# A change to a kernel

A Trainium2 kernel in Tile. Each change is traced through the code before it is run; then its result is given, and at the end why.

## The inputs

From the reference program:

~~~python
D_MODEL = 1024
BATCH = 1
SEQ = 512
DEPTH = 2
GRID_W = 64
CTX_LEN = 256
CONV_WIDTH = 512
CONV_K = 31
N_HEADS = 8
QK_DIM = 64
V_DIM = 2 * QK_DIM
ATTN_WIDTH = N_HEADS * V_DIM
QK_COLS = N_HEADS * 2 * QK_DIM
D_FF = 4 * D_MODEL
ROPE_BASE = 10000.0
N_FREQ_AXIS = QK_DIM // 4
Q_BLOCK = 128
EPS = 1e-6
CONV_OFF = 0
Q_OFF = CONV_OFF + 2 * CONV_WIDTH
K_OFF = Q_OFF + QK_COLS
V_OFF = K_OFF + QK_COLS
GATE_OFF = V_OFF + ATTN_WIDTH
IN_COLS = GATE_OFF + 2 * D_MODEL
kernel_name = "hybrid_conformer_diffattn_dit_block"
_drawn_inputs = setup_inputs
def setup_inputs(seed: int = 0) -> dict:
    key = jax.random.key(seed)
    ks = jax.random.split(key, 26)
    f = jnp.float32
    nrm = lambda k, shape, s: (jax.random.normal(k, shape, f) * s).astype(f)
    return {
        "x": nrm(ks[0], (BATCH, SEQ, D_MODEL), 1.0),
        "c": nrm(ks[1], (BATCH, D_MODEL), 1.0),
        "ctx": nrm(ks[2], (BATCH, CTX_LEN, D_MODEL), 1.0),
        "c_ctx": nrm(ks[3], (D_MODEL,), 1.0),
        "w_ada": nrm(ks[4], (DEPTH, D_MODEL, 6 * D_MODEL), 0.5 * D_MODEL ** -0.5),
        "b_ada": nrm(ks[5], (DEPTH, 6 * D_MODEL), 0.02),
        "norm1_g": 1.0 + nrm(ks[6], (DEPTH, D_MODEL), 0.02),
        "w_in": nrm(ks[7], (DEPTH, D_MODEL, IN_COLS), D_MODEL ** -0.5),
        "b_gate": nrm(ks[8], (DEPTH, 2 * D_MODEL), 0.02),
        "q_norm_g": 1.0 + nrm(ks[9], (DEPTH, QK_DIM), 0.02),
        "k_norm_g": 1.0 + nrm(ks[10], (DEPTH, QK_DIM), 0.02),
        "lam_q": nrm(ks[11], (DEPTH, 2, QK_DIM), 0.1),
        "lam_k": nrm(ks[12], (DEPTH, 2, QK_DIM), 0.1),
        "attn_norm_g": 1.0 + nrm(ks[13], (DEPTH, V_DIM), 0.02),
        "w_dw": nrm(ks[14], (DEPTH, CONV_K, CONV_WIDTH), CONV_K ** -0.5),
        "b_dw": nrm(ks[15], (DEPTH, CONV_WIDTH), 0.02),
        "conv_ln_g": 1.0 + nrm(ks[16], (DEPTH, CONV_WIDTH), 0.02),
        "conv_ln_b": nrm(ks[17], (DEPTH, CONV_WIDTH), 0.02),
        "w_conv_out": nrm(ks[18], (DEPTH, CONV_WIDTH, D_MODEL), CONV_WIDTH ** -0.5),
        "w_attn_out": nrm(ks[19], (DEPTH, ATTN_WIDTH, D_MODEL), ATTN_WIDTH ** -0.5),
        "w_out": nrm(ks[20], (DEPTH, D_MODEL, D_MODEL), D_MODEL ** -0.5),
        "norm2_g": 1.0 + nrm(ks[21], (DEPTH, D_MODEL), 0.02),
        "w_mlp1": nrm(ks[22], (DEPTH, D_MODEL, D_FF), D_MODEL ** -0.5),
        "w_mlp2": nrm(ks[23], (DEPTH, D_FF, D_MODEL), D_FF ** -0.5),
    }
def setup_inputs(seed=0):
    import zlib
    import numpy as np
    out = dict(_drawn_inputs(seed))
    spreads = {}
    factors = {'norm1_g': 8.0,
     'b_gate': 8.0,
     'q_norm_g': 8.0,
     'k_norm_g': 8.0,
     'lam_q': 6.775,
     'lam_k': 5.47,
     'attn_norm_g': 8.0,
     'b_dw': 8.0,
     'conv_ln_g': 8.0,
     'conv_ln_b': 8.0,
     'norm2_g': 4.277}
    for name, (base, spread) in spreads.items():
        noise = np.random.default_rng([zlib.crc32(name.encode()), seed]).standard_normal(out[name].shape)
        drawn = base * np.exp(spread * noise) if base else spread * noise
        out[name] = __import__('jax').numpy.asarray(drawn.astype(out[name].dtype))
    for name, factor in factors.items():
        out[name] = (out[name] * factor).astype(out[name].dtype)
    return out
~~~

## The kernel

This version passes the check below. Parts that the changes do not touch are left out, as marked.

~~~python
import math
from contextlib import ExitStack
import concourse.bass as bass
import concourse.tile as tile
from concourse import mybir
from concourse._compat import with_exitstack
F32 = mybir.dt.float32
F32R = mybir.dt.float32r
AF = mybir.ActivationFunctionType
ALU = mybir.AluOpType
AX = mybir.AxisListType
P = 128
D = 1024
KT = D // P
SEQ = 512
CTX = 256
NT = SEQ + CTX
NTT = NT // P
DEPTH = 2
H = 8
QK = 64
CW = 512
CT = CW // P
TAPS = 31
PAD = TAPS // 2
FF = 4096
EPS = 1e-6
Q_OFF = 2 * CW
K_OFF = Q_OFF + D
V_OFF = K_OFF + D
G_OFF = V_OFF + D
ZW = PAD + SEQ + PAD + CTX + PAD
ZC = PAD + SEQ + PAD
C_ID, C_ONE, C_SGN, C_COS, C_SIN, C_END = 0, 128, 256, 384, 640, 896
R_BADA, R_N1, R_N2, R_BG, R_BDW, R_LNG, R_LNB, R_ANG, R_C, R_CC, R_END = (
    0, 48, 56, 64, 80, 84, 88, 92, 93, 101, 109)
LAT = slice(0, SEQ)
CTXS = slice(SEQ, NT)
def f32(ap):
    return ap.bitcast(F32)
# ... lines 41 to 47 left out
):
    nc = tc.nc
    PSUM = bass.MemoryType.PSUM
    DRAM = bass.MemoryType.DRAM
    cpool = ctx.enter_context(tc.tile_pool(name="cpool", bufs=1))
    lpool = ctx.enter_context(tc.tile_pool(name="lpool", bufs=2))
    wpool = ctx.enter_context(tc.tile_pool(name="wpool", bufs=2))
    hpool = ctx.enter_context(tc.tile_pool(name="hpool", bufs=1))
    spool = ctx.enter_context(tc.tile_pool(name="spool", bufs=2))
    dpool = ctx.enter_context(tc.tile_pool(name="dpool", bufs=1, space=DRAM))
    psA = ctx.enter_context(tc.tile_pool(name="psA", bufs=2, space=PSUM))
    def mm_tile(name):
        return psA.tile([P, 512], F32, tag="mm", name=name)
    def split(hi, lo, src, lo_eng=None):
        nc.scalar.activation(out=hi, in_=src, func=AF.Copy)
        (lo_eng or nc.vector).tensor_tensor(out=lo, in0=src, in1=f32(hi), op=ALU.subtract)
    def raw_slab(src, name):
        r = state["tp"].tile([P, KT, 256], F32, tag="raw", name=name, bufs=state["nraw"])
        nc.sync.dma_start(r, src)
        return r
    def load_slab(src, name, shape=(KT, 256), lo_eng=None):
        r = state["tp"].tile([P, *shape], F32, tag="raw", name=f"r_{name}", bufs=state["nraw"])
        if isinstance(src, (list, tuple)):
            for dst, s in src:
                nc.sync.dma_start(r[:, :, dst], s)
        else:
            state["load"] = nc.sync.dma_start(r, src)
        hi = wpool.tile([P, *shape], F32R, tag="whi", name=f"h_{name}")
        lo = wpool.tile([P, *shape], F32R, tag="wlo", name=f"l_{name}")
        half = shape[0] // 2
        engs = lo_eng if isinstance(lo_eng, tuple) else (lo_eng, lo_eng)
        for k, eng in zip((slice(0, half), slice(half, shape[0])), engs):
            split(hi[:, k], lo[:, k], r[:, k], eng)
        return hi, lo
    def rows(src, col0, ncols):
        return src[:, col0 : col0 + ncols].rearrange("(k p) n -> p k n", p=P)
    def mm3(ps, st, mv, first, last):
        (sh, sl), (mh, ml) = st, mv
        nc.tensor.matmul(ps, sh, mh, start=first, stop=False)
        nc.tensor.matmul(ps, sh, ml, start=False, stop=False)
        nc.tensor.matmul(ps, sl, mh, start=False, stop=last)
    def fm_block(ps, w, m0, a, toks, nk=KT, lo_last=False):
# ... lines 90 to 101 left out
    cst = cpool.tile([P, C_COS], F32, name="cst")
    nc.sync.dma_start(cst, consts[:, :C_COS])
    ident = cst[:, C_ID : C_ID + P]
    ones = cst[:, C_ONE : C_ONE + P]
    mhalf = cpool.tile([P, 8], F32, name="mhalf")
    nc.gpsimd.memset(mhalf, -0.5)
    xs_d = [dpool.tile([P, KT, NT], F32, name=f"xs_d{i}") for i in range(DEPTH)]
    at_d = [dpool.tile([H, P, NT], F32, name=f"at_d{i}") for i in range(DEPTH)]
    rs_d = [dpool.tile([H, SEQ if i == DEPTH - 1 else NT], F32, name=f"rs_d{i}")
            for i in range(DEPTH)]
    state = {}
    both = nc.vector, nc.gpsimd
    first = {}
    def qk_slab(i, h, lo_eng=None):
        return load_slab([(slice(0, P), rows(w_in[i], Q_OFF + h * P, P)),
                          (slice(P, 256), rows(w_in[i], K_OFF + h * P, P))], f"wqk{i}_{h}",
                         lo_eng=lo_eng)
    def v_slab(i, pr, lo_eng=None):
        return load_slab(rows(w_in[i], V_OFF + 256 * pr, 256), f"wv{i}_{pr}", lo_eng=lo_eng)
    def layer_params(i):
        L = {}
        mi = state["mi"]
        sm = state["tp"].tile([P, 512], F32, tag="t2k", bufs=state["nt"], name=f"sm{i}")
        sm = sm[:, : 2 * P].rearrange("p (a b) -> p a b", a=2)
        nc.sync.dma_start(sm, small[i])
        ps = mi(f"smps{i}")
        for j in range(2):
            nc.tensor.transpose(ps[:, j * P : j * P + P], sm[:, j], ident)
        both = lpool.tile([P, 2, P], F32, tag="cols", name=f"cols{i}")
        nc.vector.tensor_copy(both.rearrange("p a b -> p (a b)"), ps[:, : 2 * P])
        cols = L["cols"] = both[:, 0]
        L["wdc"] = both[:, 1]
        tmp = state["tp"].tile([P, 512], F32, tag="t2k", bufs=state["nt"], name=f"lp{i}")
        gr = lpool.tile([P, 2, QK], F32, tag="gr", name=f"gr{i}", bufs=1)
        nc.sync.dma_start(gr[:, 0, :], q_norm_g[i].partition_broadcast(P))
        nc.sync.dma_start(gr[:, 1, :], k_norm_g[i].partition_broadcast(P))
        nc.vector.tensor_scalar(gr[:, 1, :], gr[:, 1, :], 8.0, None, ALU.mult)
        cs = state["tp"].tile([P, 512], F32, tag="t2k", bufs=state["nt"], name=f"cs{i}")
        nc.sync.dma_start(cs, consts[:, C_COS:C_END])
        cosT = cs[:, :256].rearrange("p (t d) -> p t d", t=4)
        sinT = cs[:, 256:].rearrange("p (t d) -> p t d", t=4)
        tC = lpool.tile([P, 4, 2, QK], F32, tag="tC", name=f"tC{i}", bufs=1)
        tS = lpool.tile([P, 4, 2, QK], F32, tag="tS", name=f"tS{i}", bufs=1)
        hq = QK // 2
        for s in range(2):
            nc.vector.tensor_tensor(
                out=tC[:, :, s, :], in0=cosT,
                in1=gr[:, s, :].unsqueeze(1).to_broadcast([P, 4, QK]), op=ALU.mult)
            for a, b in ((0, hq), (hq, 0)):
                nc.vector.tensor_tensor(
                    out=tS[:, :, s, a : a + hq], in0=sinT[:, :, a : a + hq],
                    in1=gr[:, s, b : b + hq].unsqueeze(1).to_broadcast([P, 4, hq]),
                    op=ALU.mult)
        L["gr"], L["tC"], L["tS"] = gr, tC, tS
        lam_init = 0.8 - 0.6 * math.exp(-0.3 * i)
        lq, lk = tmp[0:2, 2 * QK : 3 * QK], tmp[0:2, 3 * QK : 4 * QK]
        nc.sync.dma_start(lq, lam_q[i])
        nc.sync.dma_start(lk, lam_k[i])
        nc.vector.tensor_tensor(out=lq, in0=lq, in1=lk, op=ALU.mult)
        ls = tmp[0:2, 4 * QK : 4 * QK + 1]
        nc.vector.tensor_reduce(out=ls, in_=lq, axis=AX.X, op=ALU.add)
        nc.scalar.activation(out=ls, in_=ls, func=AF.Exp)
        ps = mi(f"lamps{i}")
        nc.tensor.matmul(ps[:, 0:1], cst[0:2, C_SGN : C_SGN + P], ls, start=True, stop=True)
        nlam = lpool.tile([P, 1], F32, tag="nlam", name=f"nlam{i}")
        nc.vector.tensor_scalar(nlam, ps[:, 0:1], -lam_init, None, ALU.add)
        L["nlam"] = nlam
        ag = lpool.tile([P, 1], F32, tag="ag", name=f"ag{i}")
        nc.vector.tensor_scalar(ag, cols[:, R_ANG : R_ANG + 1], 1.0 - lam_init, None, ALU.mult)
        L["ag"] = ag
        L["ad"] = lpool.tile([P, 2, 48], F32, tag="ad", name=f"ad{i}")
        L["A1"] = lpool.tile([P, 2, KT], F32, tag="A1", name=f"A1{i}")
        L["A2"] = lpool.tile([P, 2, KT], F32, tag="A2", name=f"A2{i}")
        return L
    def ada_slab(i, L, s):
        mi = state["mi"]
        r = raw_slab(rows(w_ada[i], 256 * s, 256), f"ada{i}_{s}")
        ps = mi(f"adaps{i}_{s}")
        for k in range(KT):
            j = k % 4
            nc.tensor.matmul(ps[32 * j : 32 * j + 32, :256], cvec[:, k, :], r[:, k, :],
                             start=k < 4, stop=k >= 4, tile_position=(0, 32 * j))
        if state["nt"] == 3:
            sb = state["tp"].tile([P, 512], F32, tag="t2k", bufs=3, name=f"adasb{i}_{s}")[:, :256]
        else:
            sb = spool.tile([P, 512], F32, tag="dg", name=f"adasb{i}_{s}", bufs=1)[:, :256]
        nc.scalar.activation(out=sb, in_=ps[:, :256], func=AF.Copy)
        pc = ps[:, 256:512]
        for m in range(2):
            nc.tensor.transpose(pc[:, m * P : m * P + P], sb[:, m * P : m * P + P], ident)
        ad = L["ad"][:, :, 2 * s : 2 * s + 2]
        for q in range(2):
            nc.vector.tensor_reduce(
                out=ad[:, q], in_=pc.rearrange("p (m j r) -> p m j r", m=2, j=4)[:, :, :, q],
                axis=AX.X, op=ALU.add)
        nc.vector.tensor_tensor(
            out=ad, in0=ad,
            in1=L["cols"][:, R_BADA + 2 * s : R_BADA + 2 * s + 2].unsqueeze(1)
            .to_broadcast([P, 2, 2]),
            op=ALU.add)
    def ada_gain(L, which, ks=slice(0, KT)):
        par, r0, nm = ((1, R_N1, "A1"), (4, R_N2, "A2"))[which]
        for s in range(2):
            nc.vector.scalar_tensor_tensor(
                out=L[nm][:, s, ks], in0=L["ad"][:, s, par * KT + ks.start : par * KT + ks.stop],
                scalar=1.0, in1=L["cols"][:, r0 + ks.start : r0 + ks.stop],
                op0=ALU.add, op1=ALU.mult)
    def rstd_bcast(colsum, n, scale, name):
        ms = spool.tile([P, 8], F32, tag="ms", name=f"ms_{name}")
        nc.vector.tensor_scalar(ms[:, :n], colsum, scale, EPS, ALU.mult, ALU.add)
        nc.gpsimd.tensor_tensor(out=ms[:, :n], in0=ms[:, :n], in1=mhalf[:, :n], op=ALU.pow)
        dg = spool.tile([P, 4, P], F32, tag="dg", name=f"dg_{name}", bufs=1)
        for t in range(n):
            nc.vector.tensor_scalar(dg[:, t, :], ident, ms[:, t : t + 1], None, ALU.mult)
        return dg
    def bcast(ps, dg, n):
        nc.tensor.matmul(ps[:, : n * P], ones, dg[:, :n, :].rearrange("p t d -> p (t d)"),
                         start=True, stop=True)
    def norm_mod(xt, acc, toks, s, A, sh, hh, hl, name):
        mi = state["mi"]
        n = (toks.stop - toks.start) // P
        W = n * P
        ps = mi(f"nc_{name}")
        for t in range(n):
            lo = toks.start + t * P
            nc.tensor.matmul(ps[:, t : t + 1], acc[:, lo : lo + P], ones[:, 0:1],
                             start=True, stop=True)
        dg = rstd_bcast(ps[:, :n], n, 1.0 / D, name)
        rb = mi(f"nb_{name}")
        bcast(rb, dg, n)
        for k in range(KT):
            u = state["xp"].tile([P, 512], F32, tag="u", bufs=3, name=f"nu_{name}_{k}")
# ... lines 234 to 236 left out
            o = u[:, :W] if k % 2 else hh[:, k, toks]
            nc.scalar.activation(out=o, in_=u[:, :W], func=AF.Identity, bias=sh[:, s, k : k + 1])
            if k % 2:
                split(hh[:, k, toks], hl[:, k, toks], u[:, :W], nc.gpsimd)
            else:
                nc.vector.scalar_tensor_tensor(
                    out=hl[:, k, toks], in0=u[:, :W], scalar=sh[:, s, k : k + 1],
                    in1=f32(hh[:, k, toks]), op0=ALU.add, op1=ALU.subtract)
    def sumsq(acc, xt, k, toks, name):
        if k == 0:
            nc.scalar.activation(out=acc[:, toks], in_=xt[:, k, toks], func=AF.Square)
        else:
            sq = state["xp"].tile([P, 512], F32, tag="u", bufs=3, name=f"nsq_{name}_{k}")
            W = toks.stop - toks.start
            nc.scalar.activation(out=sq[:, :W], in_=xt[:, k, toks], func=AF.Square)
            nc.vector.tensor_tensor(out=acc[:, toks], in0=acc[:, toks], in1=sq[:, :W], op=ALU.add)
    xpool = tc.tile_pool(name="xpool0", bufs=1, side="right", reuse_waits="tile")
    xp = xpool.__enter__()
    mpool = tc.tile_pool(name="mi0", bufs=2, space=PSUM)
    mp = mpool.__enter__()
    state["mi"] = lambda name: mp.tile([P, 512], F32, tag="mi", name=name)
    state["tp"], state["nraw"], state["nt"] = xp, 4, 3
    XN = xp.tile([P, KT, NT], F32, tag="XN", name="XN0")
    X = xp.tile([P, KT, NT], F32, tag="X", name="X0")
    stp_ = tc.tile_pool(name="stage", bufs=4, reuse_waits="tile")
    stp = stp_.__enter__()
    xns = [stp.tile([P, D], F32, tag="xn", name=f"xn{t}", bufs=2) for t in range(NTT)]
    xrs = []
    for t in range(NTT):
        xr = stp.tile([P, D], F32, tag="xr", name=f"xr{t}", bufs=4)
        src = x[0, t * P : t * P + P, :] if t < 4 else ctx_in[0, (t - 4) * P : (t - 3) * P, :]
        nc.sync.dma_start(xr, src)
        xrs.append(xr)
        if t == 1:
            L = layer_params(0)
    w_qk = qk_slab(0, 0, nc.gpsimd)
    def flip(dst, src, t, name):
        for h in range(2):
            ps = mm_tile(f"{name}_{h}")
            for k in range(4):
                nc.tensor.transpose(ps[:, k * P : k * P + P],
                                    src[:, (4 * h + k) * P : (4 * h + k + 1) * P], ident)
            o = dst[:, 4 * h : 4 * h + 4, t * P : t * P + P]
            i_ = ps.rearrange("p (k d) -> p k d", k=4)
            if h == 0:
                nc.scalar.activation(out=o, in_=i_, func=AF.Copy)
            else:
                nc.vector.tensor_copy(o, i_)
    rs = xp.tile([P, 8], F32, name="rs")
    for t in range(NTT):
        xn = xns[t]
        nc.scalar.activation(out=xn, in_=xrs[t], func=AF.Square, accum_out=rs[:, t : t + 1])
        r = rs[:, t : t + 1]
        nc.vector.tensor_scalar(r, r, 1.0 / D, EPS, ALU.mult, ALU.add)
        nc.gpsimd.tensor_tensor(out=r, in0=r, in1=mhalf[:, 0:1], op=ALU.pow)
        nc.vector.tensor_scalar(xn, xrs[t], r, None, ALU.mult)
        flip(X, xrs[t], t, f"xT{t}")
        flip(XN, xn, t, f"nT{t}")
    cvec = cpool.tile([P, KT, 32], F32, name="cvec")
    nc.gpsimd.memset(cvec, 0.0)
    sg = xp.tile([P, 16], F32, name="sg")
    nc.scalar.activation(out=sg, in_=L["cols"][:, R_C : R_C + 16], func=AF.Sigmoid)
    for s in range(2):
        nc.vector.tensor_tensor(
            out=cvec[:, :, s], in0=L["cols"][:, R_C + 8 * s : R_C + 8 * s + 8],
            in1=sg[:, 8 * s : 8 * s + 8], op=ALU.mult)
    hh = hpool.tile([P, KT, NT], F32R, tag="hh", name="h1h_0")
    hl = hpool.tile([P, KT, NT], F32R, tag="hl", name="h1l_0")
    ps_qk = [mm_tile(f"qk0_0_{t}") if t < 2 else
             mp.tile([P, 512], F32, tag="q0", name=f"qk0_0_{t}", bufs=4) for t in range(NTT)]
    def qk_part(k):
        for t in range(NTT):
            ts = slice(t * P, t * P + P)
            mm3(ps_qk[t][:, :256], (hh[:, k, ts], hl[:, k, ts]),
                (w_qk[0][:, k, :], w_qk[1][:, k, :]), k == 0, k == KT - 1)
# ... lines 312 to 332 left out
    def turn_tile(name):
        return mp.tile([P, 512], F32, tag="q0", name=name, bufs=4)
    for i in range(DEPTH):
        last = i == DEPTH - 1
# ... lines 337 to 340 left out
        cols = L["cols"]
        wi = w_in[i]
        qpool = tc.tile_pool(name=f"qpool{i}", bufs=2, side="right", reuse_waits="tile")
        qp = qpool.__enter__()
        apool = tc.tile_pool(name=f"apool{i}", bufs=2, reuse_waits="tile")
        ap = apool.__enter__()
        state["tp"], state["nraw"] = ap, 1
        def tp_tile(name):
            return pX.tile([P, 512], F32, tag="tp", name=name)
        def hst(k, t):
            s = slice(t * P, t * P + P)
            return hh[:, k, s], hl[:, k, s]
        zt = [None] * CT
        Z = None
        conv_w = {}
        CONV_NEXT = {("a", 0): ("a", 1), ("a", 1): ("g", 0), ("g", 0): ("g", 1)}
        def conv_load(part, s):
            return load_slab(rows(wi, (CW if part == "g" else 0) + 256 * s, 256), f"wc{part}{i}_{s}")
        def conv_a(s):
            nonlocal Z
            if Z is None:
                Z = qp.tile([P, CT, ZC if last else ZW], F32, tag="qk", name=f"z{i}")
# ... lines 363 to 365 left out
            for m in range(2):
                cc = 2 * s + m
                z = zt[cc] = Z[:, cc]
                for g in groups:
                    W = g.stop - g.start
# ... lines 371 to 377 left out
        def conv_g(s):
            w = conv_w.pop(("g", s), None) or conv_load("g", s)
            for m in range(2):
                cc = 2 * s + m
                for g in groups:
                    W = g.stop - g.start
# ... lines 384 to 386 left out
                    sgt = ap.tile([P, 768], F32, tag="e0", name=f"sg{i}_{cc}_{g.start}", bufs=2)
# ... lines 388 to 393 left out
        wg = {}
        def gate_slab(half, s, lo_eng=None):
            wg[half, s] = load_slab(rows(wi, G_OFF + half * D + 256 * s, 256),
                                    f"wg{i}_{half}_{s}", lo_eng=lo_eng)
        def conv_g1_ahead():
            g = conv_g(1)
            yield next(g)
            gate_slab(1, 0, nc.gpsimd)
            yield from g
            gate_slab(1, 1)
        sqs = [ap.tile([P, 4, QK + 1], F32, tag=f"sqe{n}", name=f"sqe{i}_{n}", bufs=1) for n in range(2)]
# ... lines 405 to 409 left out
        def qk_head(h):
            pre = first.pop("ps") if h == 0 else []
            w = first.pop("w") if h == 0 else qk_slab(i, h, both)
            QA = qp.tile([P, 4 * NT + 2 * nv], F32R, tag="qk", name=f"qk{i}_{h}")
            QH = QA[:, : 4 * NT].rearrange("p (g d) -> p g d", g=4)
            QL = QA[:, 4 * NT :].rearrange("p (g d) -> p g d", g=2)
            R = ap.tile([P, NTT, 4], F32, tag="rqk", name=f"rqk{i}_{h}")
            QKt[h] = QH, QL
            def project(t):
# ... lines 419 to 422 left out
                rw = ap.tile([P, 4, QK], F32, tag="rw", name=f"rw{i}_{h}_{t}", bufs=4)
# ... lines 424 to 432 left out
                d = ap.tile([P, 4, 2, QK], F32, tag="dup", name=f"dup{i}_{h}_{t}", bufs=3)
                if t < 4:
                    a = ap.tile([P, 4, QK], F32, tag="sc", name=f"ra{i}_{h}_{t}", bufs=4)
                    b = ap.tile([P, 4, QK], F32, tag="sc", name=f"rb{i}_{h}_{t}", bufs=4)
# ... lines 437 to 469 left out
            def ctx_keys():
                ps = mm_tile(f"kc{i}_{h}")
                fm_block(ps[:, :CTX], w, P, lambda k: (hh[:, k], hl[:, k]), CTXS)
                kc = ap.tile([P, 4, QK], F32, tag="sc", name=f"kc{i}_{h}", bufs=4)
                kc = kc.rearrange("p g d -> p (g d)")
                nc.scalar.activation(out=kc, in_=ps[:, :CTX], func=AF.Copy)
                return kc
            def ctx_norm(kc):
# ... lines 478 to 480 left out
                rw = ap.tile([P, 4, QK], F32, tag="rw", name=f"rwc{i}_{h}", bufs=4)
# ... lines 482 to 490 left out
                d = ap.tile([P, 4, 2, QK], F32, tag="dup", name=f"dupc{i}_{h}", bufs=3)
# ... lines 492 to 496 left out
            def ctx_turn(d):
                tp = mm_tile(f"kcD{i}_{h}")
                for g in range(4):
                    nc.tensor.transpose(tp[:, g * P : g * P + P],
                                        d[:, g].rearrange("p a d -> p (a d)"), ident)
                tpv = tp.rearrange("p (j m d) -> p m j d", j=2, m=2)
                o = QH[:, 2:4, CTXS].rearrange("p m (j d) -> p m j d", j=2)
                nc.scalar.activation(out=o, in_=tpv, func=AF.Copy)
                nc.vector.tensor_tensor(out=o[QK:], in0=tpv[QK:], in1=f32(o[QK:]),
                                        op=ALU.subtract)
# ... lines 507 to 526 left out
        def with_late(gen):
            old, late[:] = list(late), []
            for c_ in gen:
                yield c_
                if old:
                    old.pop(0)()
                    yield 0.5
            for f_ in old:
                f_()
                yield 0.5
        def v_pair(pr):
            w = first.pop("v") if pr == 0 and "v" in first else v_slab(i, pr, both)
            vh, vl = (ap.tile([P, NTT, 256], F32R, tag=tg, name=f"{tg}{i}_{pr}")
# ... lines 540 to 549 left out
        def attend(h):
            QH, QL = QKt[h]
            vh, vl = Vt[h]
            U = {}
            def scores(t):
# ... lines 555 to 558 left out
                if j == 0:
                    ng = 2 if lat else 1
                    U[u] = dict(
                        nk=nk, kb=kb, gw=nk // ng,
                        wT=[[ap.tile([P, 3, 256], F32R, tag=tg, name=f"{tg}{i}_{h}_{u}_{g}",
                                     bufs=3) for tg in ("wth", "wtl")] for g in range(ng)],
                        es2=ap.tile([P, 2], F32, tag="es2", name=f"es2{i}_{h}_{u}"))
# ... lines 566 to 568 left out
                st = ap.tile([P, 8], F32, tag="st", name=f"st{nm}", bufs=4)
                for m in range(2):
                    S = pS.tile([P, 768], F32, tag="S", name=f"S{nm}_{m}")
# ... lines 572 to 582 left out
                    e = ap.tile([P, 768], F32, tag=f"e{m}", name=f"e{m}{nm}", bufs=2 - m)
# ... lines 584 to 597 left out
            def turn(t):
                u, j = t // 2, t % 2
                wt, gw = W.pop(t), U[u]["gw"]
                js = slice(j * P, j * P + P)
                for g, (th, tl) in enumerate(U[u]["wT"]):
                    tp = tp_tile(f"wT{i}_{h}_{t}_{g}")
                    for q in range(gw):
                        kk = g * gw + q
                        nc.tensor.transpose(tp[:, q * P : q * P + P],
                                            wt[:, kk * P : kk * P + P], ident)
                    split(th[:, :gw, js], tl[:, :gw, js],
                          tp[:, : gw * P].rearrange("p (q d) -> p q d", q=gw))
            def values(u):
                d = U[u]
                nk, kb, gw = d["nk"], d["kb"], d["gw"]
                av = pX.tile([P, 512], F32, tag="av", name=f"av{i}_{h}_{u}")
# ... lines 614 to 618 left out
                sq = ap.tile([P, 256], F32, tag="osq", name=f"osq{i}_{h}_{u}", bufs=1)
                nc.scalar.activation(out=sq, in_=av[:, :256], func=AF.Square)
                uo = ap.tile([P, 256], F32, tag="uo", name=f"uo{i}_{h}_{u}")
# ... lines 622 to 624 left out
            def finish(u):
                d = U.pop(u)
                pc = d["av"][:, 256:258]
                for j in range(2):
                    nc.tensor.matmul(pc[:, j : j + 1], d["sq"][:, j * P : j * P + P],
                                     ones[:, 0:1], start=True, stop=True)
                r = rsall[:, h * qt_n + 2 * u : h * qt_n + 2 * u + 2]
                for j in range(2):
                    nc.scalar.activation(out=r[:, j : j + 1], in_=pc[:, j : j + 1],
                                         func=AF.Identity, scale=1.0 / P,
                                         bias=d["es2"][:, j : j + 1])
                nc.gpsimd.tensor_tensor(out=r, in0=r, in1=mhalf[:, :2], op=ALU.pow)
            alone = h == H - 1
            W = {}
# ... lines 639 to 656 left out
        rsall = spool.tile([P, H * qt_n], F32, tag="rsall", name=f"rsall{i}", bufs=1)
        def spill_rstd():
            n = H * qt_n
            ps = mm_tile(f"rsT{i}")
            nc.tensor.transpose(ps[:n, :P], rsall, ident)
            row = spool.tile([P, 4, P], F32, tag="dg", name=f"rst{i}", bufs=1)[:, 0]
            nc.vector.tensor_copy(row[:n], ps[:n, :P])
            nc.sync.dma_start(rs_d[i].rearrange("h (t p) -> (h t) p", p=P), row[:n])
            yield 0.5
        def drain(gen):
            for _ in gen:
                pass
        def chain_(*gens):
            for g in gens:
                yield from g
        def with_carry(gen):
            old, carry[:] = list(carry), []
            for n, cst_ in enumerate(gen):
                yield cst_
                for _ in range(2):
                    if old:
                        c_, f_, a_ = old.pop(0)
                        f_(a_)
                        yield c_
            for c_, f_, a_ in old:
                f_(a_)
                yield c_
        def rest_of(steps):
            for c_, f_, a_ in steps:
                f_(a_)
                yield c_ + 2.0
        def merge(main, fill, ratio):
            due = 0.0
            for cst_ in main:
                due += cst_ * ratio
                while fill is not None and due > 0:
                    try:
                        due -= next(fill)
                    except StopIteration:
                        fill = None
            if fill is not None:
                drain(fill)
        def part(gen, n):
            for _ in range(n):
                c_ = next(gen, None)
                if c_ is None:
                    return
                yield c_
# ... lines 705 to 729 left out
        pspool = tc.tile_pool(name=f"psS{i}", bufs=2, space=PSUM, reuse_waits="tile")
        pS = pspool.__enter__()
        psx = tc.tile_pool(name=f"psX{i}", bufs=1, space=PSUM, reuse_waits="tile")
# ... lines 733 to 762 left out
        gpool = tc.tile_pool(name=f"gpool{i}", bufs=1, reuse_waits="tile")
        gp = gpool.__enter__()
        state["tp"], state["nraw"], state["nt"] = gp, 2, 4
        mcp = tc.tile_pool(name=f"psC{i}", bufs=2, space=PSUM, reuse_waits="tile")
        mc = mcp.__enter__()
        mip = tc.tile_pool(name=f"psM{i}", bufs=4, space=PSUM, reuse_waits="tile")
        mi_ = mip.__enter__()
        state["mi"] = lambda name: mi_.tile([P, 512], F32, tag="mi", name=name)
        def ps_for(g, name):
            if g.start:
                return mc.tile([P, 512], F32, tag="mc", name=name)
            return mm_tile(name)
        def g3(name, dt=F32):
            return gp.tile([P, NT], dt, tag="g3", name=name, bufs=16)
        wdc = L["wdc"]
        CV = nv if last else SEQ + PAD + CTX
        CA = qp.tile([P, CT, CV], F32, tag="qk", name=f"cacc{i}")
# ... lines 780 to 795 left out
        def some_taps(n):
            for _ in range(n):
                next(tap, None)
        branch = [(h, g) for g in groups for h in range(0, H, 512 // (g.stop - g.start))]
        ready = []
        def branch_load(h, g):
            W = g.stop - g.start
            per = 512 // W
            r = gp.tile([P, 512], F32, tag="t2k", bufs=4,
                        name=f"ar{i}_{h}_{g.start}").rearrange("p (h d) -> p h d", h=per)
            nc.sync.dma_start(r, at_d[i][h : h + per, :, g].rearrange("h p d -> p h d"))
            rb = gp.tile([P, 512], F32, tag="ar", bufs=3, name=f"arb{i}_{h}_{g.start}")
# ... lines 808 to 814 left out
        for half, lst in ((1, ga), (0, gc)):
            for s in range(4):
# ... lines 817 to 822 left out
                for m in range(2):
# ... lines 824 to 826 left out
                    for g in groups:
                        W = g.stop - g.start
# ... lines 829 to 837 left out
        CH = qp.tile([P, CT, nv], F32R, tag="qk", name=f"ch{i}")
        def layer_norm():
            bank, vs = {}, {}
            for a0, W, t0 in cgr:
                mu = bank[t0] = state["mi"](f"ln{i}_{t0}")
                tot = gp.tile([P, 512], F32, tag="ar", bufs=3, name=f"tot{i}_{t0}")[:, :W]
# ... lines 844 to 848 left out
                v = vs[t0] = gp.tile([P, 512], F32, tag="t2k", bufs=4, name=f"vs{i}_{t0}")
                for cc in range(CT):
# ... lines 851 to 855 left out
                    else:
                        sq = gp.tile([P, 512], F32, tag="ar", bufs=3, name=f"csq{i}_{t0}_{cc}")
# ... lines 858 to 862 left out
            for a0, W, t0 in cgr:
# ... lines 864 to 867 left out
                dg[t0] = rstd_bcast(pc[:, :n], n, 1.0 / CW, f"cv{i}_{t0}")
            yield
            for a0, W, t0 in cgr:
                rb = bank[t0]
                bcast(rb, dg[t0], W // P)
                for cc in range(CT):
                    dd = ca[cc][:, a0 : a0 + W]
                    g_c = cols[:, R_LNG + cc : R_LNG + cc + 1]
                    b_c = cols[:, R_LNB + cc : R_LNB + cc + 1]
                    nc.vector.scalar_tensor_tensor(out=dd, in0=dd, scalar=g_c, in1=rb[:, :W],
                                                   op0=ALU.mult, op1=ALU.mult)
                    sgt = gp.tile([P, 512], F32, tag="ar", bufs=3, name=f"cs{i}_{t0}_{cc}")
                    nc.scalar.activation(out=sgt[:, :W], in_=dd, func=AF.Sigmoid, bias=b_c)
                    nc.vector.scalar_tensor_tensor(out=dd, in0=dd, scalar=b_c, in1=sgt[:, :W],
                                                   op0=ALU.add, op1=ALU.mult)
                    nc.scalar.activation(out=CH[:, cc, t0 : t0 + W], in_=dd, func=AF.Copy)
        ah, al = hh, hl
        while branch:
            if not ready:
                branch_load(*branch[0])
            (h, g), r = branch.pop(0), ready.pop(0)
            split(ah[:, h : h + r.shape[1], g], al[:, h : h + r.shape[1], g], r)
        for s in range(4):
            w = load_slab(rows(w_attn_out[i], 256 * s, 256), f"wao{i}_{s}")
            if not state.get("ada_done"):
                ada_slab(i, L, 16 + s)
            for g in groups:
                W = g.stop - g.start
# ... lines 896 to 903 left out
            if s == last:
                drain(tap)
                ln = layer_norm()
            if s >= last:
                next(ln, None)
        CL = hpool.tile([P, KT, NT], F32R, tag="hl", name=f"cl{i}")
        for cc in range(CT):
# ... lines 911 to 914 left out
        for s in range(2):
            w = load_slab(w_conv_out[i][:, 512 * s : 512 * s + 512]
                          .rearrange("(k p) n -> p k n", p=P), f"wco{i}_{s}", shape=(CT, 512))
            if not state.get("ada_done"):
                ada_slab(i, L, 20 + 2 * s)
                ada_slab(i, L, 21 + 2 * s)
            for m in range(4):
                mb = 4 * s + m
                for g in groups:
                    W = g.stop - g.start
# ... lines 925 to 930 left out
                for g in groups:
                    rr[g.start] = gp.tile([P, 512], F32, tag="ar", bufs=3,
                                          name=f"mr{i}_{mb}_{g.start}")[:, : g.stop - g.start]
                    nc.vector.tensor_tensor(out=rr[g.start], in0=ga[mb][:, g], in1=gc[mb][:, g],
                                            op=ALU.add)
                mh[mb] = g3(f"mh{i}_{mb}", F32R)
                ml[mb] = g3(f"ml{i}_{mb}", F32R)
                for g in groups:
                    split(mh[mb][:, g], ml[mb][:, g], rr[g.start])
        qpool.__exit__(None, None, None)
        if not state.get("ada_done"):
            ada_gain(L, 1)
        gate1 = L["ad"][:, :, 2 * KT : 3 * KT]
        sh2 = L["ad"][:, :, 3 * KT : 4 * KT]
        gate2 = L["ad"][:, :, 5 * KT : 6 * KT]
        xpool = tc.tile_pool(name=f"xpool{i + 1}", bufs=1, side="right", reuse_waits="tile")
        xp = xpool.__enter__()
        X = xp.tile([P, KT, NT], F32, tag="X", name=f"X{i + 1}")
        acc = xp.tile([P, NT], F32, tag="acc", name=f"acc{i}_2")
        state["xp"] = xp
        for k in range(KT):
            nc.sync.dma_start(X[:, k, :nv], xs_d[i][:, k, :nv])
        def residual(mb, g, ps, gate):
            W = g.stop - g.start
            s = int(g.start >= SEQ)
            nc.vector.scalar_tensor_tensor(
                out=X[:, mb, g], in0=ps[:, :W], scalar=gate[:, s, mb : mb + 1], in1=X[:, mb, g],
                op0=ALU.mult, op1=ALU.add)
        def out_block(w, s, g, m, hidden, gate, nm, stats):
            mb = 2 * s + m
            W = g.stop - g.start
            ps = ps_for(g, f"{nm}_{mb}_{g.start}")
            fm_block(ps[:, :W], w, m * P, hidden, g)
            residual(mb, g, ps, gate)
            if stats:
                sumsq(acc, X, mb, g, f"s{nm}_{g.start}")
        def out_slabs(load, hidden, gate, nm, norm=None, after=None, ahead=()):
            for s in range(2 if norm else 4):
                w = load(s)
                for g in halves if norm else groups:
                    for m in range(2):
                        out_block(w, s, g, m, hidden, gate, nm, norm)
                if after:
                    after(s)
            if norm:
                ws = {s: load(s) for s in (2, 3)}
                for g in halves:
                    for s in (2, 3):
                        for m in range(2):
                            out_block(ws[s], s, g, m, hidden, gate, nm, norm)
                        if g is halves[-1]:
                            if s - 2 < len(ahead):
                                ahead[s - 2]()
                    norm(g)
                if after:
                    after(2)
                    after(3)
        h2h = hpool.tile([P, KT, NT], F32R, tag="hh", name=f"h2h{i}")
        h2l = hpool.tile([P, KT, NT], F32R, tag="hl", name=f"h2l{i}")
        def norm2(g):
            norm_mod(X, acc, g, int(g.start >= SEQ), L["A2"], sh2, h2h, h2l, f"n2_{i}_{g.start}")
        w1 = {}
        def mlp1_slab(cch, s):
            w1[cch, s] = load_slab(rows(w_mlp1[i], 1024 * cch + 256 * s, 256),
                                   f"w1_{i}_{cch}_{s}", lo_eng=nc.gpsimd if not last and cch + s < 2 else None)
        out_slabs(lambda s: load_slab(rows(w_out[i], 256 * s, 256), f"wo{i}_{s}"),
                  lambda k: (mh[k], ml[k]), gate1, f"o{i}", norm2, None,
                  (lambda: mlp1_slab(0, 0), lambda: mlp1_slab(0, 1)))
        if not last:
            Ln = layer_params(i + 1)
            acc = xp.tile([P, NT], F32, tag="acc", name=f"acc{i}_3")
            ada_todo = list(range(24))
            hh = hpool.tile([P, KT, NT], F32R, tag="hh", name=f"h1h_{i + 1}")
            hl = hpool.tile([P, KT, NT], F32R, tag="hl", name=f"h1l_{i + 1}")
        for cch in range(4):
            fh, fl = [None] * KT, [None] * KT
            def hidden(w, mb, m, g):
                W = g.stop - g.start
                ps = ps_for(g, f"f{i}_{cch}_{mb}_{g.start}")
                fm_block(ps[:, :W], w, m * P, lambda k: (h2h[:, k], h2l[:, k]), g)
                r = gp.tile([P, 512], F32, tag="ar", bufs=3, name=f"fr{i}_{cch}_{mb}_{g.start}")
                nc.scalar.activation(out=r[:, :W], in_=ps[:, :W], func=AF.Relu)
                nc.scalar.activation(out=fh[mb][:, g], in_=r[:, :W], func=AF.Square)
                nc.gpsimd.tensor_tensor(out=r[:, :W], in0=r[:, :W], in1=r[:, :W], op=ALU.mult)
                nc.vector.tensor_tensor(out=fl[mb][:, g], in0=r[:, :W], in1=f32(fh[mb][:, g]),
                                        op=ALU.subtract)
            for mb in range(KT):
                fh[mb] = g3(f"fh{i}_{cch}_{mb}", F32R)
                fl[mb] = g3(f"fl{i}_{cch}_{mb}", F32R)
            for s0 in ((0, 2), (2, 3), (3, 4)) if cch == 0 else ((n, n + 1) for n in range(4)):
                for s in range(*s0):
                    if (cch, s) not in w1:
                        mlp1_slab(cch, s)
                ws = {s: w1.pop((cch, s)) for s in range(*s0)}
                for g in halves if cch == 0 and s0[0] == 0 else groups:
                    for s in range(*s0):
                        for m in range(2):
                            hidden(ws[s], 2 * s + m, m, g)
                if not last and ada_todo:
                    for _ in range(*s0):
                        ada_slab(i + 1, Ln, ada_todo.pop(0))
            fin = cch == 3
            if fin and not last:
                ada_gain(Ln, 0)
            def norm1(g):
                if g is CTXS:
                    qk_start()
                norm_mod(X, acc, g, int(g.start >= SEQ), Ln["A1"], Ln["ad"][:, :, 0:KT], hh, hl,
                         f"n1_{i + 1}_{g.start}")
            def qk_start():
                w = first["w"]
                ps = first["ps"] = [(mm_tile if t < 2 else state["mi"])(f"qk{i + 1}_0_{t}")
                                    for t in range(4)]
                for k in range(KT):
                    for t in range(4):
                        ts = slice(t * P, t * P + P)
                        mm3(ps[t][:, :256], (hh[:, k, ts], hl[:, k, ts]),
                            (w[0][:, k, :], w[1][:, k, :]), k == 0, k == KT - 1)
            def after(s):
                if not last and ada_todo:
                    ada_slab(i + 1, Ln, ada_todo.pop(0))
                if fin and not last:
                    nc.sync.dma_start(xs_d[i + 1][:, 2 * s : 2 * s + 2, :],
                                      X[:, 2 * s : 2 * s + 2, :])
                if fin and last:
                    for t in range(4):
                        ps = state["mi"](f"oT{s}_{t}")
                        for m in range(2):
                            nc.tensor.transpose(ps[:, m * P : m * P + P],
                                                X[:, 2 * s + m, t * P : t * P + P], ident)
                        ot = gp.tile([P, 512], F32, tag="t2k", bufs=4, name=f"ot{s}_{t}")
                        if t % 2:
                            nc.scalar.activation(out=ot[:, :256], in_=ps[:, :256], func=AF.Copy)
                        else:
                            nc.vector.tensor_copy(ot[:, :256], ps[:, :256])
                        nc.sync.dma_start(out[0, t * P : t * P + P, 256 * s : 256 * s + 256],
                                          ot[:, :256])
            out_slabs(
                lambda s: load_slab(
                    w_mlp2[i][1024 * cch : 1024 * cch + 1024, 256 * s : 256 * s + 256]
                    .rearrange("(k p) n -> p k n", p=P), f"w2_{i}_{cch}_{s}", lo_eng=None if last else both),
                lambda k: (fh[k], fl[k]), gate2, f"r{i}_{cch}",
                norm1 if fin and not last else None, after,
                (lambda: first.update(w=qk_slab(i + 1, 0, nc.gpsimd)),
                 lambda: first.update(v=v_slab(i + 1, 0, nc.gpsimd))) if fin and not last else ())
        if not last:
            while ada_todo:
                ada_slab(i + 1, Ln, ada_todo.pop(0))
            state["ada_done"] = True
            ada_gain(Ln, 1)
            L = Ln
        for pl in (gpool, xpool):
            pl.__exit__(None, None, None)
        early, turn_tile = (mip, mcp), state["mi"]
    for pl in early:
        pl.__exit__(None, None, None)
_INS = ['x', 'c', 'ctx', 'c_ctx', 'w_ada', 'b_ada', 'norm1_g', 'w_in', 'b_gate', 'q_norm_g',
        'k_norm_g', 'lam_q', 'lam_k', 'attn_norm_g', 'w_dw', 'b_dw', 'conv_ln_g', 'conv_ln_b',
        'w_conv_out', 'w_attn_out', 'w_out', 'norm2_g', 'w_mlp1', 'w_mlp2']
_OUTS = [((1, SEQ, D), 'float32')]
def _constants():
# ... lines 1092 to 1100 left out
    col = (n % 64).astype(np.float32)
    ang = np.concatenate([row[:, None] * inv, col[:, None] * inv], axis=1).astype(np.float32)
    cs, sn = np.cos(ang).astype(np.float32), np.sin(ang).astype(np.float32)
    for t in range(4):
        r = slice(t * P, t * P + P)
        a[:, C_COS + 64 * t : C_COS + 64 * t + 64] = np.concatenate([cs[r], cs[r]], axis=1)
        a[:, C_SIN + 64 * t : C_SIN + 64 * t + 64] = np.concatenate([-sn[r], sn[r]], axis=1)
    a[0, C_SGN : C_SGN + P] = -1.0
    a[1, C_SGN : C_SGN + P] = 1.0
    return a
def _small(g):
    import numpy as np
    a = np.zeros((DEPTH, P, 2, P), np.float32)
    for i in range(DEPTH):
        for r, v in ((R_BADA, g["b_ada"][i]), (R_N1, g["norm1_g"][i]), (R_N2, g["norm2_g"][i]),
                     (R_BG, g["b_gate"][i]), (R_BDW, g["b_dw"][i]), (R_LNG, g["conv_ln_g"][i]),
                     (R_LNB, g["conv_ln_b"][i]), (R_ANG, g["attn_norm_g"][i]),
                     (R_C, g["c"][0]), (R_CC, g["c_ctx"])):
            rows = v.reshape(-1, P)
            a[i, r : r + len(rows), 0] = rows
        a[i, : TAPS * CT, 1] = g["w_dw"][i].reshape(TAPS * CT, P)
    return a
def kernel(**inputs):
    import numpy as _np
# ... lines 1125 to 1133 left out
    for name, a in given.items():
        arrays[f"in_{name}_dram"] = a
        args.append(nc.dram_tensor(f"in_{name}_dram", a.shape, _mybir.dt.from_np(a.dtype), kind="ExternalInput").ap())
    for i, (shape, dtype) in enumerate(_OUTS):
        dt = _mybir.dt.from_np(_np.dtype(dtype))
        args.append(nc.dram_tensor(f"out_{i}_dram", shape, dt, kind="ExternalOutput").ap())
# ... lines 1140 to 1142 left out
    got = tuple(r.results[0][f"out_{i}_dram"] for i in range(len(_OUTS)))
    return got[0]
~~~

## The check

Each version is built for the chip and then run in the instruction-level simulator with its race detector on. The run must end, and the outputs must be finite and agree with the reference within bounds. A version can fail by a data race, a semaphore race, a deadlock, NaN or inf, wrong values, a read of memory that it has not written, or a refusal by the build. The simulator fills memory that was never written with NaN and refuses most reads of bytes that still belong to an earlier tile. Tile gives a tile its slot at its first write; tiles of one tag take their slots in the order in which the code first writes them, while other ready work may be reordered; a deadlock over slots is found when the kernel is built.

## Change 1, to the kernel above

~~~diff
--- before.py
+++ after.py
@@ -199,6 +199,42 @@
             in1=L["cols"][:, R_BADA + 2 * s : R_BADA + 2 * s + 2].unsqueeze(1)
             .to_broadcast([P, 2, 2]),
             op=ALU.add)
+    def ada_rows(i, L):
+        def load(n):
+            r = state["rp"].tile([P, KT // 2, 256], F32, tag="araw", bufs=1, name=f"ar{i}_{n}")
+            nc.sync.dma_start(r, rows(w_ada[i], 256 * (n // 2), 256)[:, 4 * (n % 2) : 4 * (n % 2) + 4])
+            return r
+        r = load(0)
+        for n in range(48):
+            s = n // 2
+            if n % 2 == 0:
+                a = state["tp"].tile([P, 512], F32, tag="t2k", bufs=state["nt"], name=f"adaac{i}_{s}")
+                a = a.rearrange("p (q n) -> p q n", q=2)
+            for j in range(4):
+                k = 4 * (n % 2) + j
+                for q in range(2):
+                    if k == 0:
+                        nc.scalar.activation(out=a[:, q], in_=r[:, j], func=AF.Copy,
+                                             scale=cvec[:, k, q : q + 1])
+                    else:
+                        nc.vector.scalar_tensor_tensor(
+                            out=a[:, q], in0=r[:, j], scalar=cvec[:, k, q : q + 1], in1=a[:, q],
+                            op0=ALU.mult, op1=ALU.add)
+            if n < 47:
+                r = load(n + 1)
+            yield
+            if n % 2:
+                ps = state["mi"](f"adaps{i}_{s}")
+                for m in range(4):
+                    nc.tensor.transpose(ps[:, m * P : m * P + P],
+                                        a[:, m // 2, m % 2 * P : m % 2 * P + P], ident)
+                ad = L["ad"][:, :, 2 * s : 2 * s + 2]
+                nc.vector.tensor_reduce(out=ad, in_=ps.rearrange("p (q m k) -> p q m k", q=2, m=2),
+                                        axis=AX.X, op=ALU.add)
+                nc.vector.tensor_tensor(
+                    out=ad, in0=ad,
+                    in1=L["cols"][:, R_BADA + 2 * s : R_BADA + 2 * s + 2].unsqueeze(1)
+                    .to_broadcast([P, 2, 2]), op=ALU.add)
     def ada_gain(L, which, ks=slice(0, KT)):
         par, r0, nm = ((1, R_N1, "A1"), (4, R_N2, "A2"))[which]
         for s in range(2):
@@ -964,12 +1000,14 @@
             residual(mb, g, ps, gate)
             if stats:
                 sumsq(acc, X, mb, g, f"s{nm}_{g.start}")
-        def out_slabs(load, hidden, gate, nm, norm=None, after=None, ahead=()):
+        def out_slabs(load, hidden, gate, nm, norm=None, after=None, ahead=(), tick=None):
             for s in range(2 if norm else 4):
                 w = load(s)
                 for g in halves if norm else groups:
                     for m in range(2):
                         out_block(w, s, g, m, hidden, gate, nm, norm)
+                        if tick and g is LAT:
+                            tick()
                 if after:
                     after(s)
             if norm:
@@ -992,16 +1030,21 @@
         w1 = {}
         def mlp1_slab(cch, s):
             w1[cch, s] = load_slab(rows(w_mlp1[i], 1024 * cch + 256 * s, 256),
-                                   f"w1_{i}_{cch}_{s}", lo_eng=nc.gpsimd if not last and cch + s < 2 else None)
+                                   f"w1_{i}_{cch}_{s}", lo_eng=None if last else nc.gpsimd)
         out_slabs(lambda s: load_slab(rows(w_out[i], 256 * s, 256), f"wo{i}_{s}"),
                   lambda k: (mh[k], ml[k]), gate1, f"o{i}", norm2, None,
                   (lambda: mlp1_slab(0, 0), lambda: mlp1_slab(0, 1)))
         if not last:
             Ln = layer_params(i + 1)
             acc = xp.tile([P, NT], F32, tag="acc", name=f"acc{i}_3")
-            ada_todo = list(range(24))
+            rpool = tc.tile_pool(name="araw", bufs=1, reuse_waits="tile")
+            state["rp"] = rpool.__enter__()
+            ada_todo = ada_rows(i + 1, Ln)
             hh = hpool.tile([P, KT, NT], F32R, tag="hh", name=f"h1h_{i + 1}")
             hl = hpool.tile([P, KT, NT], F32R, tag="hl", name=f"h1l_{i + 1}")
+        def ada_step():
+            if not last:
+                next(ada_todo, None)
         for cch in range(4):
             fh, fl = [None] * KT, [None] * KT
             def hidden(w, mb, m, g):
@@ -1011,7 +1054,7 @@
                 r = gp.tile([P, 512], F32, tag="ar", bufs=3, name=f"fr{i}_{cch}_{mb}_{g.start}")
                 nc.scalar.activation(out=r[:, :W], in_=ps[:, :W], func=AF.Relu)
                 nc.scalar.activation(out=fh[mb][:, g], in_=r[:, :W], func=AF.Square)
-                nc.gpsimd.tensor_tensor(out=r[:, :W], in0=r[:, :W], in1=r[:, :W], op=ALU.mult)
+                nc.scalar.activation(out=r[:, :W], in_=r[:, :W], func=AF.Square)
                 nc.vector.tensor_tensor(out=fl[mb][:, g], in0=r[:, :W], in1=f32(fh[mb][:, g]),
                                         op=ALU.subtract)
             for mb in range(KT):
@@ -1026,11 +1069,11 @@
                     for s in range(*s0):
                         for m in range(2):
                             hidden(ws[s], 2 * s + m, m, g)
-                if not last and ada_todo:
-                    for _ in range(*s0):
-                        ada_slab(i + 1, Ln, ada_todo.pop(0))
+                            if g is LAT and (s, m) != (3, 1):
+                                ada_step()
             fin = cch == 3
             if fin and not last:
+                drain(ada_todo)
                 ada_gain(Ln, 0)
             def norm1(g):
                 if g is CTXS:
@@ -1047,8 +1090,6 @@
                         mm3(ps[t][:, :256], (hh[:, k, ts], hl[:, k, ts]),
                             (w[0][:, k, :], w[1][:, k, :]), k == 0, k == KT - 1)
             def after(s):
-                if not last and ada_todo:
-                    ada_slab(i + 1, Ln, ada_todo.pop(0))
                 if fin and not last:
                     nc.sync.dma_start(xs_d[i + 1][:, 2 * s : 2 * s + 2, :],
                                       X[:, 2 * s : 2 * s + 2, :])
@@ -1068,14 +1109,13 @@
             out_slabs(
                 lambda s: load_slab(
                     w_mlp2[i][1024 * cch : 1024 * cch + 1024, 256 * s : 256 * s + 256]
-                    .rearrange("(k p) n -> p k n", p=P), f"w2_{i}_{cch}_{s}", lo_eng=None if last else both),
+                    .rearrange("(k p) n -> p k n", p=P), f"w2_{i}_{cch}_{s}", lo_eng=None if last else nc.gpsimd),
                 lambda k: (fh[k], fl[k]), gate2, f"r{i}_{cch}",
-                norm1 if fin and not last else None, after,
+                norm1 if fin and not last else None, after, tick=ada_step, ahead=
                 (lambda: first.update(w=qk_slab(i + 1, 0, nc.gpsimd)),
                  lambda: first.update(v=v_slab(i + 1, 0, nc.gpsimd))) if fin and not last else ())
         if not last:
-            while ada_todo:
-                ada_slab(i + 1, Ln, ada_todo.pop(0))
+            rpool.__exit__(None, None, None)
             state["ada_done"] = True
             ada_gain(Ln, 1)
             L = Ln
~~~

### Trace

1. The hunks in diff order.
   - `ada_rows` is a new generator. It uses pool `state["rp"]` (tag `araw`, bufs=1), tag `t2k` in `state["tp"]`, one `mi` PSUM tile per slab, and `L["ad"]`.
   - `out_slabs` gains `tick`, called after LAT blocks.
   - `mlp1_slab` moves its low-part subtract to GpSimd for the non-last layer.
   - After `layer_params(i + 1)`, pool `araw` opens, `ada_todo` becomes a generator and `ada_step` is defined.
   - `hidden` squares `r` in place on ScalarE instead of GpSimd.
   - The `ada_slab` calls in the MLP loop, in `after` and in the tail go away. `ada_step` and a `drain` before `ada_gain(Ln, 0)` replace them.
   - The `w2` low parts move to GpSimd for the non-last layer, and `rpool` closes before `gpool`.

2. Shapes of the load. `rows(w_ada[i], 256 * (n // 2), 256)` is [128, 8, 256]. The slice `4 * (n % 2)` onward keeps 4 planes, which matches the tile [P, 4, 256]. For n=0 it gives slab 0, k 0..3; for n=1 slab 0, k 4..7; for n=23 slab 11, k 4..7; for n=47 slab 23, k 4..7. Columns end at 256*24 = 6144, the width of `w_ada`. `load(n + 1)` is guarded by `n < 47`, so no load reaches n=48.

3. Is `a` written before it is accumulated? At even n, j=0, k is 0 and ScalarE writes `a[:, q]` for q=0 and q=1, 256 columns each, all 512 of the tile. Every later k is an in-place `scalar_tensor_tensor` with `in1` and `out` the same pattern. At odd n, k runs 4..7, never 0, so the same `a` continues. Every element has a first write before its first read, and Tile orders ACT to DVE.

4. Operands. `cvec[:, k, q : q + 1]` is a [P,1] fp32 SBUF scalar. Columns 0 and 1 of `cvec` are filled by the SiLU products before the layer loop, and the rest by memset. On VectorE, `in0`, `in1` and the scalar all start at partition 0, so the two-quadrant hang described in the Trainium skill's VectorE page does not arise. On ScalarE, the skill's activation page allows the scale to be a per-partition pointer. Here the function is Copy, and the activation-tables page says only that Copy has its own operand handling. A pointer scale is an ordinary form of the instruction, but its acceptance with Copy is not spelled out, so a small doubt stays.

5. The maths of the reduction. `a[p, q, c]` holds the sum over k of `w[k*128+p, 256s+c] * cvec[p,k,q]`. Transpose m takes `a[:, m // 2, m % 2 * P ...]`: m=0 is q0 low, m=1 q0 high, m=2 q1 low, m=3 q1 high. They fill ps columns 0..511, exactly one bank. The view `(q m k)` with q=2, m=2 has k=128. Reducing k leaves [P,2,2] indexed (q, m). `ad` is `[:, :, 2s:2s+2]`, also (q, m), and the bias is broadcast over q as in `ada_slab`. The values equal the old ones up to rounding order. The four transposes do not accumulate onto one another, so bits cleared across the bank lose nothing.

6. When are the sums complete? The reduce for slab s runs on the resume after the yield of odd n. The last is n=47, which finishes on the 49th `next`. Could `ada_gain(Ln, 0)` read an unwritten part of `ad`? `drain(ada_todo)` sits directly before it and runs the generator to its end, whatever number of ticks `halves` produces. If `halves` and `groups` each contain LAT once, ticks are 7+8 per chunk, 45 after three chunks and 52 after the fourth MLP-1 phase, so the drain finds nothing. Any later tick would only call `next(ada_todo, None)` on an exhausted generator. `norm1`, which reads `Ln["ad"]`, and `ada_gain(Ln, 1)` both come later.

7. Slots. `araw` has one: `load(n + 1)` is written in code after all 8 reads of `r` for n, so it waits only for earlier instructions. `a` is held across one yield. In the non-last MLP no other `t2k` tile is requested, since `ot` belongs to the last layer. With 4 slots, slab s reuses that of s-4, whose transposes are already issued. `ps` is allocated and read within a single resume, and `mi` has 4 slots. `qk_start` holds two of these after the drain, as before. No cycle over slots appears in the printed code.

8. Space: 4 KiB is added near the limit, so bytes are needed.
   - cpool 1536+32+1024 = 2592.
   - lpool: cols 2048, gr 512, tC 2048, tS 2048, nlam 64, ag 64, ad 768, A1 128, A2 128, together 7808.
   - wpool 32768. hpool 49152. spool 64+2048+192 = 2304. Subtotal 94624.
   - gpool: raw 16384, t2k 8192, g3 49152, ar 6144, together 79872, giving 174496.
   - xpool: X 24576, acc 3072, u 6144, together 33792, giving 208288.
   - Adding 4096 gives 212384, against about 208 KiB. It fits with about 450 bytes over.

   The existing sum of `gpool` with `qpool` (two `qk` slots of 18432) is 94624+79872+36864 = 211360, which builds. That bounds any unseen tags of the pools in this sum to at most about 1,500 bytes. Unseen lines could hold a tag above about 450 bytes; the printed lines show none.

9. Pool nesting. `araw` opens on the left after `gpool` and closes before it, while `xpool` is on the right. Its bytes 174496..178592 overlap the old `qpool`, which began at about 176,000. Does an old read race the first load? `reuse_waits="tile"` is set on this pool as on `xpool` and the next `qpool`, and Tile generates the waits for the earlier users of its bytes. In the last layer neither `rpool` nor `ada_todo` is touched: `ada_step` tests `last`, and the exit is under `if not last`.

10. `hidden`: ScalarE reads `r` into `fh`, then squares `r` in place, then VectorE subtracts. The second Square writes after the first has read, and `fl` reads the squared `r` under Tile's dependencies. `fh` is the rounded form of the same square, so hi plus lo is preserved.

11. GpSimd subtracts in `mlp1_slab` and `w2` read SBUF `r` and `hi` and write SBUF `lo`; no PSUM is involved. `lo_eng` as a single engine becomes a pair in `load_slab`. The call passes `norm` and `after` positionally, then `tick=` and `ahead=`, where the conditional still covers the whole tuple. Tile names `ar1_n` differ from the three-part `ar{i}_{h}_{start}`.

12. Weighing. The riskiest new access is the reuse of the single `araw` slot over former `qpool` bytes, closed by Tile's waits for the earlier users of those bytes and by reads preceding `load(n + 1)` in code. The remaining risks are build refusals: about 450 bytes of margin, and Copy with a pointer scale. Neither is shown to fail. The forecast is that the version should pass.

Verdict before the run: it passes the check (chance of passing: 83 in 100).

### Result

The version passed the check. It also gave the right result on a Trainium2 chip.

## Why change 1 passed

A near version deadlocked:

~~~text
DeadlockException: Deadlock detected!
Tile cl0_8039 (needed by I-8040, InstTensorTensor from kernel.py::948) is waiting for a slot of tag 'hl' of pool 'hpool' (bufs=1); all of that tag's slots are held by h1l_0_335.
Tile yc0_2_0_8168 (needed by I-8169, InstMatmult from kernel.py::93) is waiting for a slot of tag 'mm' of pool 'psA' (bufs=2); all of that tag's slots are held by yc0_0_0_8092, yc0_1_0_8130.
Tile yc0_2_512_8182 (needed by I-8183, InstMatmult from kernel.py::93) is waiting for a slot of tag 'mc' of pool 'psC0' (bufs=2); all of that tag's slots are held by yc0_0_512_8106, yc0_1_512_8144.
[cut]
~~~

From that version to this one:

~~~diff
--- before.py
+++ after.py
@@ -1041,9 +1041,9 @@
             state["rp"] = rpool.__enter__()
             ada_todo = ada_rows(i + 1, Ln)
+            hh = hpool.tile([P, KT, NT], F32R, tag="hh", name=f"h1h_{i + 1}")
+            hl = hpool.tile([P, KT, NT], F32R, tag="hl", name=f"h1l_{i + 1}")
         def ada_step():
             if not last:
                 next(ada_todo, None)
-            hh = hpool.tile([P, KT, NT], F32R, tag="hh", name=f"h1h_{i + 1}")
-            hl = hpool.tile([P, KT, NT], F32R, tag="hl", name=f"h1l_{i + 1}")
         for cch in range(4):
             fh, fl = [None] * KT, [None] * KT
~~~

The line pair that could most easily have broken is `hh = hpool.tile(..., tag="hh", ...)` and `hl = hpool.tile(..., tag="hl", ...)`. In this version they stand under `if not last:` in the kernel body, before `def ada_step()`. They rebind the names that `norm_mod(..., hh, hl, ...)` in `norm1` and `qk_start` use, so the next layer's norm writes `h1h_1` and `h1l_1`.

The near version has the two lines after `next(ada_todo, None)`, indented into `ada_step`. Assignment there makes `hh` and `hl` locals of that function, and the tiles they name are never written. The kernel's own names stay on the first layer's tiles. `norm1` and `qk_start` then access `h1l_0` after `cl0` and `h2l0` have been requested from the one `hl` slot.

The message shows this: `cl0` waits for tag `hl` with `bufs=1`, held by `h1l_0`. The slot cannot be released before accesses that come later in the code than `cl0`. The waits of `yc0_2_0` on `mm` and `yc0_2_512` on `mc` are likely consequences, since the conv-out work reads `CL`. The rule is Python scoping, from the code, plus release after the last accessor. The single `araw` slot is safe because `load(n + 1)` follows all reads of `r`.

The trace in hindsight. The forecast was right. No single step decided it; steps 3, 6, 7 and 8 closed the real risks of the new generator. Step 7 is false where it says `a` is "held across one yield": it is first written at even n and transposed after the yield of odd n, so it spans two yields. The slot argument survives. The byte sums of step 8 recount correctly, including 212384.

The trace never examined where `hh` and `hl` are rebound, the place the near version broke. Step 8 leaned on unseen tags. The tick count of step 6 leaned on the unseen contents of `halves` and `groups`, but its conclusion rests on the `drain` and does not. The result settles the doubt of step 4 over Copy with a pointer scale, and the space doubt of step 8.

To carry over. When an edit inserts a nested function beside assignments that later closures read, check by indentation which scope those assignments land in. For a tag with `bufs=1`, a later access through a name left on the old tile keeps its slot needed past the next tile's first write.
